# A change to a kernel

A Trainium2 kernel in raw Bass for eight cores. Each change is traced through the code before it is run; then its result is given, and at the end why.

## The inputs

From the reference program:

~~~python
D_MODEL = 1024
BATCH = 1
SEQ = 2048
DEPTH = 1
MIX_WIDTH = D_MODEL
CONV_WIDTH = MIX_WIDTH // 2
SSM_WIDTH = MIX_WIDTH - CONV_WIDTH
CONV_KERNEL = 31
SSM_GROUP = 16
SSM_GROUPS = SSM_WIDTH // SSM_GROUP
SSM_STATE = 64
IN_COLS = 2 * CONV_WIDTH + SSM_WIDTH
FFN_HIDDEN = ((8 * D_MODEL + 3 * 256 - 1) // (3 * 256)) * 256
DT_MIN = 1e-3
DT_MAX = 1e-1
NORM_EPS = 1e-6
kernel_name = "hybrid_conformer_s5_parallel_encoder"
_drawn_inputs = setup_inputs
def setup_inputs(seed: int = 0) -> dict:
    key = jax.random.key(seed)
    ks = jax.random.split(key, 24)
    f32 = jnp.float32
    L2 = (DEPTH, 2)
    def nrm(k, shape, scale):
        return jax.random.normal(k, shape, f32) * scale
    def gain(k, shape):
        return 1.0 + 0.05 * jax.random.normal(k, shape, f32)
    n_idx = jnp.arange(SSM_STATE, dtype=f32)
    a_im_base = jnp.broadcast_to(math.pi * n_idx, L2 + (SSM_GROUPS, SSM_STATE))
    return {
        "x": jax.random.normal(ks[0], (BATCH, SEQ, D_MODEL), f32),
        "mix_norm_pre": gain(ks[1], (DEPTH, D_MODEL)),
        "mix_norm_post": gain(ks[2], (DEPTH, D_MODEL)),
        "w_in": nrm(ks[3], (DEPTH, D_MODEL, IN_COLS), D_MODEL ** -0.5),
        "conv_dw_w": nrm(ks[4], (DEPTH, CONV_KERNEL, CONV_WIDTH), CONV_KERNEL ** -0.5),
        "conv_dw_b": nrm(ks[5], (DEPTH, CONV_WIDTH), 0.02),
        "conv_ln_g": gain(ks[6], (DEPTH, CONV_WIDTH)),
        "conv_ln_b": nrm(ks[7], (DEPTH, CONV_WIDTH), 0.02),
        "ssm_a_re": -0.5 + 0.01 * jax.random.normal(ks[8], L2 + (SSM_GROUPS, SSM_STATE), f32),
        "ssm_a_im": a_im_base + 0.01 * jax.random.normal(ks[9], L2 + (SSM_GROUPS, SSM_STATE), f32),
        "ssm_log_dt": jax.random.uniform(ks[10], L2 + (SSM_GROUPS,), f32, math.log(DT_MIN), math.log(DT_MAX)),
        "ssm_b_re": nrm(ks[11], L2 + (SSM_GROUPS, SSM_STATE, SSM_GROUP), (2 * SSM_GROUP) ** -0.5),
        "ssm_b_im": nrm(ks[12], L2 + (SSM_GROUPS, SSM_STATE, SSM_GROUP), (2 * SSM_GROUP) ** -0.5),
        "ssm_c_re": nrm(ks[13], L2 + (SSM_GROUPS, SSM_GROUP, SSM_STATE), (2 * SSM_STATE) ** -0.5),
        "ssm_c_im": nrm(ks[14], L2 + (SSM_GROUPS, SSM_GROUP, SSM_STATE), (2 * SSM_STATE) ** -0.5),
        "ssm_d": nrm(ks[15], (DEPTH, SSM_WIDTH), 1.0),
        "ssm_glu_w": nrm(ks[16], (DEPTH, SSM_WIDTH, SSM_WIDTH), SSM_WIDTH ** -0.5),
        "ssm_glu_b": nrm(ks[17], (DEPTH, SSM_WIDTH), 0.02),
        "w_out": nrm(ks[18], (DEPTH, MIX_WIDTH, D_MODEL), MIX_WIDTH ** -0.5),
        "ffn_norm_pre": gain(ks[19], (DEPTH, D_MODEL)),
        "ffn_norm_post": gain(ks[20], (DEPTH, D_MODEL)),
        "ffn_w_gate": nrm(ks[21], (DEPTH, D_MODEL, FFN_HIDDEN), D_MODEL ** -0.5),
        "ffn_w_up": nrm(ks[22], (DEPTH, D_MODEL, FFN_HIDDEN), D_MODEL ** -0.5),
        "ffn_w_down": nrm(ks[23], (DEPTH, FFN_HIDDEN, D_MODEL), FFN_HIDDEN ** -0.5),
    }
def setup_inputs(seed=0):
    import zlib
    import numpy as np
    out = dict(_drawn_inputs(seed))
    spreads = {}
    factors = {'conv_ln_b': 4.017,
     'ssm_a_re': 200.0,
     'ssm_glu_b': 8.0,
     'ssm_a_im': 34.608,
     'ssm_log_dt': 37.296,
     'ssm_b_re': 48.248,
     'ssm_b_im': 48.28,
     'ssm_c_re': 47.488,
     'ssm_c_im': 48.432}
    for name, (base, spread) in spreads.items():
        noise = np.random.default_rng([zlib.crc32(name.encode()), seed]).standard_normal(out[name].shape)
        drawn = base * np.exp(spread * noise) if base else spread * noise
        out[name] = __import__('jax').numpy.asarray(drawn.astype(out[name].dtype))
    for name, factor in factors.items():
        out[name] = (out[name] * factor).astype(out[name].dtype)
    return out
~~~

## The kernel

This version passes the check below. Parts that the changes do not touch are left out, as marked.

~~~python
import math
from contextlib import ExitStack
import concourse.bass as bass
from concourse import mybir
F32 = mybir.dt.float32
F32R = mybir.dt.float32r
I32 = mybir.dt.int32
ALU = mybir.AluOpType
ACT = mybir.ActivationFunctionType
P = 128
CORES = 8
EPS = 1e-6
# ... lines 13 to 15 left out
CH = 8
GQ = 8
# ... lines 18 to 21 left out
HALO = 16
UB = 512
# ... lines 24 to 35 left out
def hybrid_encoder(nc, t):
# ... lines 37 to 39 left out
    TOK, D = x_own.shape
    KD = D // P
    NT = TOK // P
    TAPS, CT = CONV_TAPS, D // 2 // P
    CW = CT * P
    G, H = GROUPS, GROUP
    NP_ = P // 2
    T = x_rows.shape[0]
    NC = T // CH
    OC = TOK // CH
    RC = NC - OC
    NSUP = RC // SUP
    NBLK = T // UB
    CIN = TOK + 2 * HALO
# ... lines 54 to 76 left out
    with ExitStack() as ctx:
        def sb(name, shape, dt=F32, scope=ctx):
            return scope.enter_context(nc.sbuf_tensor(name, shape, dt))
        def sem(name):
            return ctx.enter_context(nc.semaphore(name))
        def sems(name, n):
            return [sem(f"{name}{i}") for i in range(n)]
        def over(*layouts):
            made, sizes = [], []
            for layout in layouts:
                size = 0
                with ExitStack() as scope:
                    for name, shape, *dt in layout:
                        made.append(scope.enter_context(nc.sbuf_tensor(name, shape, *(dt or [F32]))))
                        size += -(-math.prod(shape[1:]) // 8) * 8
                sizes.append(size)
            sb("under_" + layouts[0][0][0], [P, max(sizes)])
            return made
        ident = sb("ident", [P, P])
        mean_w = sb("mean_w", [P, P])
# ... lines 97 to 119 left out
        epsc = sb("epsc", [P, 1])
# ... lines 121 to 137 left out
        u_own = sb("u_own", [P, G, OC])
# ... lines 139 to 143 left out
        br_t = cst[:, 0:3 * G].rearrange("p (g n) -> p g n", n=OC // RUN - 1)
        pt = sb("pt", [P, GQ, H, CH])
        sup = sb("sup", [P, 2, G, NSUP])
        b_in, own_rstd, m_in, sg = over(
            [("b_in", [P, 2, G, H])], [("own_rstd", [P, CIN])], [("m_in", [P, CH, P])],
            [("sg", [P, CT, TOK])])
        sw, gp_mix, gp_ffn = over([("sw", [P, 2, G, OC + 1])], [("gp_mix", [P, D]), ("gp_ffn", [P, D])])
        pv, pvi, pw, g12, t1, t2, chunk_pw, _, ci_t, cr_t, xb, z_ch = over(
# ... lines 152 to 154 left out
            [("xb", [P, NT, D]), ("z_ch", [P, CT, TOK])])
        g1, g2 = g12[:, 0:G * H], g12[:, G * H:2 * G * H]
        gg_even, bb, pe, s_sb, z_tok = over(
            [("gg_even", [P, 2, GQ, H, CH]), ("bb", [P, 2, G, H]), ("pe", [P, 2, G, CH])],
            [("s_sb", [P, 2, 2, GQ, PAIR])],
            [("z_tok", [P, G // GR, P])])
        gg = lambda q: (gg_even, gg_odd)[q % 2]
# ... lines 162 to 174 stand in the diff
        raw_landed = sems("raw_landed", RAW)
        raw_used = sems("raw_used", RAW)
        w_landed = sems("w_landed", XPB)
        c_landed = sems("c_landed", CT)
        shifted = sems("shifted", SLOTS)
        whi_done, split_done, used = sems("whi_done", RING), sems("split_done", RING), sems("used", RING)
        x_hi_done, x_lo_done, x_used = sems("x_hi_done", XR), sems("x_lo_done", XR), sems("x_used", XR)
        rows_landed = sems("rows_landed", 2)
        names = """table_loaded small_in w_first x_first consts_in ident_zero ident_ready pool_consts row_squares hid_up squares std_ready diag_made
# ... lines 184 to 192 stand in the diff
        s = {n: sem(n) for n in names.split()}
        u_landed = sems("u_landed", 2)
        def freed(n):
            kind, i = stream[n]
            step = 2 * i + 1
            if kind == "x":
                if step < KD:
                    return x_used[step % XR], step // XR + 1
                return x_lo_done[step % XR], (step - KD) // XR + 1
# ... lines 202 to 211 left out
        def done(i):
            if i < W_FFN:
                return s["conv_rows_done"], i - (W_FFN - RING) + 1
            return used[i % RING], (i - W_FFN) // RING + 1
        out_slot = lambda k: (W_FFN + k) % RING
        def weights_of_u_used(kk):
            step = STEPS - KD + 2 * kk + 1
# ... lines 219 to 224 left out
        def _(sp):
            def store_u(b):
                for m in range(CT):
                    sp.wait_ge(s["u_evac"], CT * b + m + 1)
                    sp.dma_start(u_d[b, m * GQ:(m + 1) * GQ].rearrange("g h j c -> (g h) (j c)"), u_st[:, m, :])\
                        .then_inc(s["u_stored"], 16)
            def load_u(unit):
                pair, q = divmod(unit, QUARTERS)
                sp.wait_ge(s["u_stored"], 16 * CT * 2 * (pair + 1))
                if unit >= 2:
                    sp.wait_ge(s["st_ready"], 4 * (unit - 1))
                for half in range(2):
                    sp.dma_start(u_sb[:, unit % 2, :, half * BC:(half + 1) * BC],
                                 u_d[2 * pair + half, q * GQ:(q + 1) * GQ].rearrange("g h j c -> (h j) g c"))\
                        .then_inc(u_landed[unit % 2], 16)
            def load_own_u():
                sp.dma_start(u_own[:], u_d[0, :, :, :, 0:OC].rearrange("g h j c -> (h j) g c"))\
                    .then_inc(s["u_own_in"], 16)
# ... lines 243 to 257 left out
            def load_toeplitz(q):
                sp.wait_ge(s["lag0_stored"], 16 * QUARTERS)
                if q:
                    sp.wait_ge(s["m_laid"], q)
                else:
                    sp.wait_ge(s["own_normed"], KD)
                for j in range(CH):
                    sp.dma_start(m_in[:, j], t_d[q, :, CH - 1 - j:2 * CH - 1 - j].rearrange("h j n -> h j n"))\
                        .then_inc(s["m_landed"], 16)
            def shift_columns(c):
                sp.wait_ge(s["c_done"], c + 1)
                if c >= SLOTS:
                    sp.wait_ge(s["conv_pe"], c - SLOTS + 1)
                for by in range(SH):
                    for q in range(SH):
                        sp.dma_start(cin_sh[by * LANES:(by + 1) * LANES, c % SLOTS, q, :],
                                     cin[q * LANES:(q + 1) * LANES, c, TAP0 + by:TAP0 + by + SPAN])\
                            .then_inc(shifted[c % SLOTS], 16)
            def load_residual():
                sp.wait_ge(s["scanned"], QUARTERS)
                for n in range(NT):
                    sp.dma_start(xb[:, n, :], x_own[n * P:(n + 1) * P, :]).then_inc(s["xb_landed"], 16)
                sp.wait_ge(s["xy_laid"], 2 * QUARTERS)
                for gain, n in ((gp_mix, "mix_norm_post"), (gp_ffn, "ffn_norm_post")):
                    sp.dma_start(gain[:], t[n][0].partition_broadcast(P)).then_inc(s["gp_in"], 16)
            load = lambda to, of: sp.dma_start(to, of).then_inc(s["consts_in"], 16)
            def load_w(kk):
                sp.dma_start(w_s[:, kk, :], w_units[W_U + kk]).then_inc(w_landed[kk], 16)
            def load_out_c(k):
                slot = out_slot(k)
                sp.wait_ge(*weights_of_u_used(slot))
                sp.dma_start(w_c[:, slot, :], w_units[W_OUT_C + k]).then_inc(c_landed[k], 16)
            def load_out_s(k):
                slot = out_slot(k)
                sp.wait_ge(s["conv_pe"], CT)
                sp.dma_start(w_s[:, slot, :], w_units[W_OUT_S + k]).then_inc(w_landed[slot], 16)
            beside = {("x", 0): (lambda: load_w(1),), ("x", 1): (lambda: load_w(2),),
                      ("x", 2): (lambda: load_w(3),),
                      ("x", 3): (lambda: load(b_in[:], t["s5_b"][:]), lambda: load(cc[:, 0:2], t["s5_c"][:]),
                                 lambda: load(dd[:].rearrange("p g h -> p (g h)"), t["s5_d"][:])),
                      ("x", 10): (lambda: store_u(0),), ("x", 13): (lambda: store_u(1), lambda: load_u(0), lambda: load_u(1)),
                      ("x", 15): (lambda: load_u(2), lambda: store_u(2)), ("w", 4): (lambda: load_u(3),),
# ... lines 300 to 311 stand in the diff
            for n, (kind, i) in enumerate(stream):
                units = x_units if kind == "x" else w_units
                if n >= RAW:
                    sp.wait_ge(*freed(n - RAW))
# ... lines 316 to 321 left out
            for n in range(2 * NT):
                cols = slice(n % 2 * 512, (n % 2 + 1) * 512)
                sp.wait_ge(s["rows_added"], 2 * NT + n + 1)
                sp.dma_start(out[n // 2 * P:(n // 2 + 1) * P, cols], xb[:, n // 2, cols]).then_inc(s["out_stored"], 16)
            sp.wait_ge(s["out_stored"], 32 * NT)
        def gg_product(engine, q, o, n, c):
            qg = slice(GQ * q, GQ * q + GQ)
            shape = [P, GQ, H, CH]
            return engine.tensor_tensor(o, pe[:, n, qg, :].unsqueeze(2).broadcast_to(shape),
                                        bb[:, c, qg, :].unsqueeze(3).broadcast_to(shape), ALU.mult)
        whole = slice(0, P)
        def step(engine, link_, cur, prev, level, gs, o, b1, b2, shape):
            pr = qr_t[:, level:level + 1, gs]
            pi = qi_t[:, level, :, gs]
            if len(shape) == 4:
                pr, pi = pr.unsqueeze(3), pi.unsqueeze(3)
            link_(engine.tensor_tensor(b1, prev, pr.broadcast_to(shape), ALU.mult), False)
            link_(engine.tensor_tensor(b2, prev[:, ::-1], pi.broadcast_to(shape), ALU.mult))
# ... lines 340 to 342 left out
        def fold_unit(engine, link_, unit, b1, b2, levels):
# ... lines 344 to 347 left out
            if levels[0] == LEVELS - 1:
                engine.wait_ge(s["st_evac"], st_evacs(2 * unit + 1, 1))
            for level in levels:
                half = n << level
                cur, prev = runs[:, :, :, SUP * n - half:], runs[:, :, :, SUP * n - 2 * half:SUP * n - half]
                of = lambda a: a.rearrange("p a g n -> p a (g n)")[:, :, 0:GQ * half]\
# ... lines 354 to 372 left out
        def low_part(engine, i):
            n = place["w", i]
            engine.wait_ge(whi_done[i % RING], splits(i))
            engine.tensor_tensor(w_lo[:, i % RING, :], raw[:, n % RAW, :], w_hi[:, i % RING, :].bitcast(F32),
                                 ALU.subtract).then_inc(split_done[i % RING], 1)
# ... lines 378 to 392 left out
        def _(pool):
            split_lo = lambda i: low_part(pool, i)
            pool.memset(ident[:], 0.0).then_inc(s["ident_zero"], 1)
# ... lines 396 to 398 left out
            pool.memset(mean_w[:], 1.0 / CW).then_inc(s["pool_consts"], 1)
            pool.memset(epsc[:], EPS).then_inc(s["pool_consts"], 1)
# ... lines 401 to 412 left out
            def chain(ins):
                chained[0] += 1
                ins.then_inc(s["pool_chain"], 1)
                pool.wait_ge(s["pool_chain"], chained[0])
# ... lines 417 to 470 left out
            def carry_powers():
# ... lines 472 to 481 left out
                fwd, bwd = slice(0, NP_), slice(NP_, P)
                for to, of in ((cr_t, ci_t[:, 0]), (ci_t[:, 0], ci_t[:, 1])):
                    for parts, slots, at in ((fwd, slice(0, NSUP), 0), (bwd, slice(4, NSUP), 0), (bwd, slice(0, 4), 3)):
                        n = slots.stop - slots.start
                        of_sup = mask[parts, slots].unsqueeze(1).broadcast_to([NP_, G, n])
                        product(to[parts, :, at:at + n], of[parts, :, slots], of_sup)
# ... lines 488 to 490 left out
            pool.wait_ge(s["step_powers"], 1)
# ... lines 492 to 494 left out
            pool.sem_inc(s["powers_made"], 1)
            start_powers()
            carry_powers()
            pool.sem_inc(s["powers_made"], 1)
            pool.wait_ge(s["lane_ready"], 1)
            pool.wait_ge(s["lag0_stored"], 16 * QUARTERS)
            pool.wait_ge(s["u_evac"], CT * NBLK)
            shape = [P, STRIDES * SH, LANES]
# ... lines 503 to 516 stand in the diff
                split_lo(i)
        @block.scalar
        def _(act):
            def scale_w(n):
                i, cols = n // 2, slice(n % 2 * UB, (n % 2 + 1) * UB)
                act.wait_ge(*((s["w_first"], 16) if n == 0 else (w_landed[i], 16)))
                act.activation(w_s[:, i, cols], w_s[:, i, cols], ACT.Copy, scale=g_mix[:, n:n + 1])\
                    .then_inc(s["scaled_done"], 1)
                act.wait_ge(s["scaled_done"], n + 1)
                act.activation(w_hi[:, i, cols], w_s[:, i, cols], ACT.Copy).then_inc(whi_done[i], 1)
            def split_hi(i):
# ... lines 528 to 530 left out
                act.activation(w_hi[:, i % RING, :], raw[:, n % RAW, :], ACT.Copy).then_inc(whi_done[i % RING], 1)
            def x_hi_step(n):
                at = place["x", n // 2]
                act.wait_ge(raw_landed[at % RAW], 16 * (at // RAW + 1))
                if n >= KD + XR:
                    act.wait_ge(x_used[n % XR], n // XR)
                act.activation(x_hi[:, n % XR, :], raw[:, at % RAW, n % 2 * UB:(n % 2 + 1) * UB], ACT.Copy)\
# ... lines 538 to 552 left out
            def copy_bc(i):
# ... lines 554 to 556 left out
                act.activation(rstd_bc[:], ps[:, 4, :], ACT.Copy).then_inc(s["bc_copied"], 1)
            def evacuate_u(b, tiles=range(CT)):
                if b:
                    act.wait_ge(s["u_stored"], 16 * CT * b)
                for m in tiles:
# ... lines 562 to 566 left out
                    act.activation(u_st[:, m, :], ps[:, m, :], ACT.Copy).then_inc(s["u_raw"], 1)
            def evacuate_e(q):
                for r in range(4):
                    act.wait_ge(s["et_ready"], 4 * q + r + 1)
                    g0 = GQ * q + 4 * (r % 2)
                    act.activation(ef[:, r // 2, g0:g0 + 4, :], ps[:, 6 + r % 2, :].rearrange("p (g n) -> p g n", g=4),
                                   ACT.Copy).then_inc(s["e_evac"], 1)
# ... lines 574 to 584 left out
            def evacuate_states(r):
# ... lines 586 to 589 left out
                if unit >= 2:
                    act.wait_ge(s["folded"], unit - 1)
# ... lines 592 to 594 left out
                for ri in range(2):
                    act.wait_ge(s["st_ready"], 2 * r + ri + 1)
# ... lines 597 to 600 left out
                    act.activation(to[0:NP_], far[0:NP_], ACT.Copy).then_inc(s["st_evac"], 1)
                    act.activation(to[NP_:P, :, ::-1, ::-1], far[NP_:P], ACT.Copy).then_inc(s["st_evac"], 1)
                    if first:
                        act.activation(sw[0:NP_, ri, g_own, 1:OC + 1], v[0:NP_, :, 0:OC], ACT.Copy)\
                            .then_inc(s["st_evac"], 1)
                        act.activation(sw[NP_:P, ri, g_own, OC:0:-1], v[NP_:P, :, 0:OC], ACT.Copy)\
                            .then_inc(s["st_evac"], 1)
# ... lines 608 to 614 left out
            def load_columns():
                act.wait_ge(s["squares"], 4 * NBLK)
# ... lines 617 to 619 left out
            def load_table(func, col):
                act.activation(std[:, col:col + 1], epsc[:, 0:1], func).then_inc(s["table_loaded"], 1)
# ... lines 622 to 650 left out
            def gate_conv(m):
                i = W_VG + 2 * m + 1
                act.wait_ge(*direct_done(i))
                if m >= 2:
                    act.wait_ge(s["c_done"], m - 1)
                act.activation(sig[:, m % 2, :], ps[:, 2 * (m % 2) + 1, 0:CIN], ACT.Sigmoid)\
                    .then_inc(s["sig_done"], 1)
            def lay_m(q):
                if q == 0:
                    act.wait_ge(s["conv_pe"], CT)
                act.wait_ge(s["m_landed"], 16 * CH * (q + 1))
                act.activation(m_sb[:, GQ * q:GQ * q + GQ, :].rearrange("p g (h j) -> p g h j", j=CH),
                               m_in[:].rearrange("p j (g h) -> p g h j", g=GQ), ACT.Copy).then_inc(s["m_laid"], 1)
            def evacuate_conv(c):
                act.wait_ge(s["conv_pe"], c + 1)
                act.activation(cv[:, c, :], ps[:, 4 + c % 2, 0:TOK], ACT.Identity,
                               bias=conv_b[:, c:c + 1]).then_inc(s["conv_done"], 1)
            def lay_xy(q):
                gs = slice(GQ * q, GQ * q + GQ)
                act.wait_ge(s["scanned"], q + 1)
                act.activation(x_y[0:NP_, :, gs, :], sw[0:NP_, :, gs, 0:OC], ACT.Copy).then_inc(s["xy_laid"], 1)
                act.activation(x_y[NP_:P, :, gs, :], sw[NP_:P, :, gs, OC - 1::-1], ACT.Copy).then_inc(s["xy_laid"], 1)
# ... lines 673 to 680 left out
            evacuate_conv(1)
            gate_conv(3)
            evacuate_states(12)
            evacuate_conv(2)
# ... lines 685 to 705 stand in the diff
            lay_xy(1)
            lay_m(3)
            load_table(ACT.Gelu_apprx_tanh, 11)
# ... lines 709 to 715 left out
            act.activation(z_by_j[:, 0:CH // 2], ps[:, 6, :].rearrange("p (j k c) -> p j k c", j=CH // 2, k=CT),
                           ACT.Copy).then_inc(s["z_placed"], 1)
            load_table(ACT.Sigmoid, 12)
            for k in range(CT):
                act.wait_ge(s["glu_ready"], 2 * (k // 2) + 2)
                act.activation(sg[:, k, :], ps[:, 4 + k // 2, (k % 2) * TOK:(k % 2 + 1) * TOK], ACT.Sigmoid,
                               bias=glu_b[:, k:k + 1]).then_inc(s["gate_done"], 1)
            load_table(ACT.Sqrt, 14)
            for i in (W_FFN, W_FFN + 1):
                split_hi(i)
            def rms_of_product(n, col, bank, before, ready, made):
                for a in range(2):
                    act.wait_ge(*made[a])
                    act.activation(sinks[n][:, a * 512:(a + 1) * 512], ps[:, bank + a, :], ACT.Square,
# ... lines 730 to 754 left out
            for m in range(FT):
# ... lines 756 to 759 left out
                act.activation(act_t[:, m % 2, :], ps[:, 2 * (m % 2), 0:TOK], ACT.Silu).then_inc(s["silu_h"], 1)
# ... lines 761 to 769 left out
        def _(v):
            made = [0]
            def link(ins, wait=True):
                made[0] += 1
                ins.then_inc(s["dve_chain"], 1)
                if wait:
                    v.wait_ge(s["dve_chain"], made[0])
# ... lines 777 to 797 left out
            def low_x(n):
                at = place["x", n // 2] % RAW
                v.wait_ge(x_hi_done[n % XR], (n - KD) // XR + 1)
                v.tensor_tensor(x_lo[:, n % XR, :], raw[:, at, n % 2 * UB:(n % 2 + 1) * UB],
                                x_hi[:, n % XR, :].bitcast(F32), ALU.subtract).then_inc(x_lo_done[n % XR], 1)
            def low_w(n):
                i, cols = n // 2, slice(n % 2 * UB, (n % 2 + 1) * UB)
                v.wait_ge(whi_done[i], n % 2 + 1)
                v.wait_ge(x_used[n % XR], n // XR + 1)
                v.tensor_tensor(w_lo[:, i, cols], w_s[:, i, cols], w_hi[:, i, cols].bitcast(F32),
                                ALU.subtract).then_inc(split_done[i], 1)
# ... lines 809 to 867 left out
            def discretise_3():
# ... lines 869 to 878 left out
                v.sem_inc(s["step_powers"], 1)
# ... lines 880 to 885 left out
            def add_d():
                v.wait_ge(s["cq_ready"], 6)
                v.wait_ge(s["lag0_ready"], 1)
                v.tensor_tensor(l0[:].rearrange("p q g h -> p (q g h)"), ps[0:H, 5, :],
                                dd[:].rearrange("p g h -> p (g h)"), ALU.add).then_inc(s["l_evac"], 1)
# ... lines 891 to 904 left out
            def output_matrices(q, ri):
# ... lines 906 to 908 left out
                else:
                    v.wait_ge(s["st_ready"], 4 * (QUARTERS + q - 2 + 1))
                for product in range(3 * ri, 3 * ri + 3):
                    f_part(v, link, q, product, pt[:])
                if ri:
                    v.sem_inc(s["f_ready"], 1)
# ... lines 915 to 922 left out
            def scale_u(i):
                v.wait_ge(s["bc_copied"], i + 1)
                for m in range(CT):
                    v.wait_ge(s["u_raw"], CT * i + m + 1)
                    v.tensor_tensor(u_st[:, m, :], u_st[:, m, :], rstd_bc[:], ALU.mult).then_inc(s["u_evac"], 1)
# ... lines 928 to 932 left out
            def left_rstd():
                v.wait_ge(s["bc_copied"], NBLK)
# ... lines 935 to 949 left out
            def fold_rest(unit):
                sum_unit(v, link, unit, t1[:], t2[:])
                v.sem_inc(s["folded"], 1)
            def scan_runs(steps):
                v.wait_ge(s["st_evac"], st_evacs(ROUNDS // 2 - 1, 1))
# ... lines 955 to 967 left out
            def scan_quarter(q):
# ... lines 969 to 979 left out
                link(v.tensor_tensor(b1, b1, b2, ALU.add))
                link(v.tensor_reduce(sw[:, :, gs, 0], b1, mybir.AxisListType.X, ALU.add))
                b1, b2 = scratch_of(2, GQ, OC // RUN - 1)
                shape = [P, 2, GQ, OC // RUN - 1]
                first = sw[:, :, gs, 0:1]
                to = sw[:, :, gs, RUN:OC:RUN]
                link(v.tensor_tensor(b1, first.broadcast_to(shape), br_t[:, gs].unsqueeze(1).broadcast_to(shape), ALU.mult),
                     False)
                link(v.tensor_tensor(b2, first[:, ::-1].broadcast_to(shape), bi_t[:, :, gs], ALU.mult))
                link(v.tensor_tensor(b1, b1, b2, ALU.add))
                link(v.tensor_tensor(to, to, b1, ALU.add))
                b1, b2 = scratch_of(2, GQ, OC // RUN, RUN - 1)
                shape = [P, GQ, OC // RUN, RUN - 1]
                runs = sw[:, :, gs, 0:OC].rearrange("p a g (i k) -> p a g i k", k=RUN)
                first, to = runs[:, :, :, :, 0:1], runs[:, :, :, :, 1:RUN]
                for ri in range(2):
                    link(v.tensor_tensor(b1[:, ri], first[:, ri].broadcast_to(shape),
                                         ar_t[:, gs, 1:RUN].unsqueeze(2).broadcast_to(shape), ALU.mult), False)
                for ri in range(2):
                    link(v.tensor_tensor(b2[:, ri], first[:, 1 - ri].broadcast_to(shape),
                                         ai_t[:, ri, gs, 1:RUN].unsqueeze(2).broadcast_to(shape), ALU.mult), ri == 1)
                flat = lambda b: b.rearrange("p a b c d -> p (a b c d)")
                link(v.tensor_tensor(flat(b1), flat(b1), flat(b2), ALU.add))
                for ri in range(2):
                    link(v.tensor_tensor(to[:, ri], to[:, ri], b1[:, ri], ALU.add), ri == 1)
                v.sem_inc(s["scanned"], 1)
            def gate_conv(m):
# ... lines 1007 to 1012 stand in the diff
            v.tensor_reduce(lane[:], ident[:].rearrange("p (b n) -> p n b", b=SH), mybir.AxisListType.X, ALU.add)\
                .then_inc(s["lane_ready"], 1)
            discretise_1()
# ... lines 1016 to 1050 left out
            v.wait_ge(s["powers_made"], 1)
# ... lines 1052 to 1062 left out
            fold_rest(0)
            fold(1)
            low_x(30)
            fold_rest(1)
# ... lines 1067 to 1072 left out
            fold_rest(2)
            fold(3)
            fold_rest(3)
            gate_conv(0)
            scan_runs(range(1, RUN // 2))
            gate_conv(1)
            scan_runs(range(RUN // 2, RUN))
# ... lines 1080 to 1087 stand in the diff
            fold(5)
# ... lines 1089 to 1098 stand in the diff
            fold(7)
            fold_rest(7)
            scan_quarter(3)
            v.wait_ge(s["zt_ready"], 2)
# ... lines 1103 to 1108 left out
            def residual(n, col, bank, gain, before, ready, last=False):
                halves = [slice(a * 512, (a + 1) * 512) for a in range(2)]
                def with_gain(a):
                    v.wait_ge(s["row_squares"], before + a + 1)
                    if a == 0:
                        v.tensor_scalar(part[:, col:col + 1], ssq[:, 2 * col:2 * col + 1], 1.0 / D, EPS, ALU.mult, ALU.add)\
# ... lines 1115 to 1121 left out
                link(v.reciprocal(rstd[:, col:col + 1], std[:, col:col + 1]))
                for a, cols in enumerate(halves):
# ... lines 1124 to 1126 left out
                    v.scalar_tensor_tensor(out=xb[:, n, cols], in0=tmp[:, n, cols], scalar=rstd[:, col:col + 1],
                                           in1=xb[:, n, cols], op0=ALU.mult, op1=ALU.add).then_inc(s["rows_added"], 1)
# ... lines 1129 to 1154 left out
        def _(pe_):
# ... lines 1156 to 1208 left out
            def project_u(n):
# ... lines 1210 to 1213 left out
                pe_.wait_ge(x_lo_done[n % XR], (n - KD) // XR + 1)
                for m in range(CT):
                    if kd == 0 and b:
                        pe_.wait_ge(s["u_raw"], CT * (b - 1) + m + 1)
                    cols = u_cols(kd, m)
# ... lines 1219 to 1241 left out
            def chunk_states(r):
# ... lines 1243 to 1246 left out
                for ri in range(2):
                    if r:
                        pe_.wait_ge(s["st_evac"], st_evacs(r - 1, ri))
# ... lines 1250 to 1252 left out
                    last.then_inc(s["st_ready"], 1)
# ... lines 1254 to 1275 left out
            def project_columns(i, bank, first):
                direct_ready(i)
                w = raw[:, place["w", i] % RAW, :].rearrange("p (k m) -> p k m", k=KD)
                for k in range(KD):
                    if first:
                        pe_.wait_ge(s["own_normed"], k + 1)
                    last = pe_.matmul(ps[:, bank, 0:CIN], w[:, k], cols[:, k, :], start=k == 0, stop=k == KD - 1)
                last.then_inc(direct_done(i)[0], 1)
            def value_gate(m, w):
                if m >= 2:
                    pe_.wait_ge(s["c_done"], m - 1)
                elif m == 1:
                    pe_.wait_ge(s["u_raw"], CT * NBLK)
                elif m == 0:
                    pe_.wait_ge(s["u_raw"], CT * (NBLK - 1) + 2)
                project_columns(W_VG + 2 * m + w, 2 * (m % 2) + w, m == 0 and w == 0)
            def convolve(c):
                if c == 0:
                    pe_.wait_ge(s["bc_copied"], NBLK)
                    pe_.wait_ge(s["l_evac"], 1)
                elif c >= 2:
                    pe_.wait_ge(s["conv_done"], c - 1)
                pe_.wait_ge(s["taps_laid"], c + 1)
                pe_.wait_ge(shifted[c % SLOTS], 16 * SH * SH * (c // SLOTS + 1))
                for j in range(STRIDES):
                    for q in range(SH):
                        last = pe_.matmul(ps[q * LANES:(q + 1) * LANES, 4 + c % 2, 0:TOK],
# ... lines 1303 to 1313 stand in the diff
            value_gate(1, 0)
            chunk_states(8)
            value_gate(1, 1)
            chunk_states(9)
# ... lines 1318 to 1322 left out
            value_gate(3, 0)
            convolve(1)
            value_gate(3, 1)
            chunk_states(12)
# ... lines 1327 to 1336 stand in the diff
                    toks = slice(n * P, (n + 1) * P)
                    halves = by_halves and n == NT - 1
                    steps = sorted(((a, j) for j in range(len(units)) for a in range(2)),
                                   key=lambda step: step if halves else step[::-1])
                    for a, j in steps:
# ... lines 1342 to 1346 left out
                        cols = slice(a * 512, (a + 1) * 512)
                        last = split_product(ps[:, base + 2 * n + a, :],
                                             (w_hi[:, i % RING, cols], w_lo[:, i % RING, cols]),
# ... lines 1350 to 1356 left out
            def conv_rows(k):
                pe_.wait_ge(c_landed[k], 16)
                pe_.wait_ge(s["silu_done"], k + 1)
                for n in range(NT):
                    for a in range(2):
                        last = pe_.matmul(ps[:, 2 * n + a, :], cv[:, k, n * P:(n + 1) * P], w_c[:, out_slot(k), a * 512:(a + 1) * 512],
                                          start=k == 0, stop=False)
                last.then_inc(s["conv_rows_done"], 1)
            def ssm_rows():
                for n in range(NT):
                    for k in range(CT):
# ... lines 1368 to 1373 left out
                        if n == NT - 1:
                            last.then_inc(s["ssm_rows_done"], 1)
                    if n == 0:
                        last.then_inc(s["mixed_ready"], 1)
            pe_.wait_ge(s["st_evac"], st_evacs(ROUNDS - 1, 1))
            pe_.wait_ge(s["u_own_in"], 16)
            def y_round(r):
                q = r // 2
                pe_.wait_ge(s["xy_laid"], 2 * (q + 1))
                pe_.wait_ge(s["f_ready"], q + 1)
                pe_.wait_ge(s["m_laid"], q + 1)
                place_, g0 = f_at[q]
                quad = lambda n: ps[OC * n:OC * (n + 1), 4 + r // 4, r % 4 * P:(r % 4 + 1) * P]
                for n in range(GR):
                    pe_.matmul(quad(n), u_own[:, GR * r + n, :], m_sb[:, GR * r + n, :], start=True, stop=False)
                for ri in range(2):
                    for n in range(GR):
                        g = GR * r + n
                        last = pe_.matmul(quad(n), x_y[:, ri, g, :], place_[:, ri, g0 + g % GQ, :], start=False,
# ... lines 1393 to 1395 left out
            def transpose_z():
                pe_.wait_ge(s["z_done"], 2)
                z = z_tok[:].rearrange("p r (h j) -> p j (r h)", j=CH)
                for j in range(CH):
                    last = pe_.transpose(ps[:, 6 + j // 4, j % 4 * P:(j % 4 + 1) * P], z[:, j], ident[:])
                    if j % 4 == 3:
                        last.then_inc(s["zt_ready"], 1)
            for k in range(CT):
                conv_rows(k)
            pe_.wait_ge(s["conv_done"], CT)
            for r in range(G // GR):
                y_round(r)
            transpose_z()
            for m in range(CT):
# ... lines 1410 to 1412 left out
                outs = slice((m % 2) * P, (m % 2 + 1) * P)
                for k in range(CT):
                    if m == 0 and k == 0:
                        pe_.wait_ge(s["z_placed"], 2)
                    last = pe_.matmul(ps[:, 4 + m // 2, (m % 2) * TOK:(m % 2 + 1) * TOK], w[:, k, outs], z_ch[:, k, :],
# ... lines 1418 to 1420 left out
            for n in range(NT):
                pe_.wait_ge(s["x1_ready"], n + 1)
                for bank in range(4):
                    for k in (bank, bank + 4):
                        at = k // 4 * TOK + n * P
# ... lines 1426 to 1432 left out
            for m in range(FT):
                if m >= 2:
                    pe_.wait_ge(s["hid_made"], m - 1)
                for w in range(2):
                    project(W_FFN + 2 * m + w, 2 * (m % 2) + w, TOK, (lambda k: pe_.wait_ge(s["lo2_done"], k + 1)) if m == 0 and w == 0 else None)
# ... lines 1438 to 1510 left out
~~~

## The check

Each version is built for the chip and then run in the instruction-level simulator with its race detector on. The run must end, and the outputs must be finite and agree with the reference within bounds. A version can fail by a data race, a semaphore race, a deadlock, NaN or inf, wrong values, a read of memory that it has not written, or a refusal by the build. The simulator fills memory that was never written with NaN and refuses most reads of bytes that still belong to an earlier tile.

## Change 1, to the kernel above

~~~diff
--- before.py
+++ after.py
@@ -162,13 +162,14 @@
         u_sb = sb("u_sb", [P, 2, GQ, PAIR])
         rows, x_cols, cin, cv, sig = over([("rows", [P, 2, D])], [("x_cols", [P, KD, CIN])],
                                           [("cin", [P, CT, CIN]), ("cv", [P, CT, TOK]), ("sig", [P, 2, CIN])])
-        x_hi, x_lo, power_tmp, bi_t, _, u_st, t_hi, t_lo, cols, x_y = over(
+        x_hi, x_lo, power_tmp, bi_t, _, u_st, t_hi, t_lo, cols, x_y, _, less_mean, minus_mean = over(
             [("x_hi", [P, XR, UB], F32R), ("x_lo", [P, XR, UB], F32R),
              ("power_tmp", [P, 2, P]), ("bi_t", [P, 2, G, OC // RUN - 1]), ("beside_t", [P, 64]), ("u_st", [P, CT, UB])],
             [("t_hi", [P, KD, TOK], F32R), ("t_lo", [P, KD, TOK], F32R)],
-            [("cols", [P, KD, CIN]), ("x_y", [P, 2, G, OC])])
+            [("cols", [P, KD, CIN]), ("x_y", [P, 2, G, OC]), ("where_bi_t", [P, 256]), ("less_mean", [P, P]),
+             ("minus_mean", [P, P])])
         sq = cin[:, :, 0:TOK]
-        ln_std, ln_mean, ln_rstd = sig[:, 0, 0:TOK], sig[:, 1, 0:TOK], sig[:, 1, 0:TOK]
+        ln_std, ln_rstd = sig[:, 0, 0:TOK], sig[:, 1, 0:TOK]
         z_by_j = z_ch[:].rearrange("p k (c j) -> p j k c", j=CH)
         ps = ctx.enter_context(nc.psum_tensor("ps", [P, 8, 512], F32))
         bank2 = lambda b: ps[:, b:b + 2, :].rearrange("p a n -> p (a n)")
@@ -184,9 +185,9 @@
             bc_ready bc_copied u_ready u_raw u_evac u_stored dve_chain act_chain angle_ready trig_ready scaled_done
             gg_made et_ready e_evac cq_zero cq_ready l_ready l_raw lt_ready lf_done lag0_ready l_evac t_stored t_placed lag0_stored
             m_landed m_laid columns_in own_rstd own_normed
-            u_own_in st_ready st_evac folded sig_done c_done lane_ready taps_laid conv_pe conv_done mean_ready mean_copied
-            dev_done conv_rows_done ssm_rows_done
-            sq_done var_ready lstd_ready lrstd_ready norm_done silu_done step_powers pool_chain powers_made scanned xy_laid f_ready
+            u_own_in st_ready st_evac folded sig_done c_done lane_ready taps_laid conv_pe conv_done less_mean_ready dev_made
+            conv_rows_done ssm_rows_done
+            sq_done var_ready lstd_ready norm_done silu_done step_powers pool_chain powers_made scanned xy_laid f_ready
             y_ready z_done zt_ready z_placed glu_ready gate_done s_done
             xb_landed gp_in mixed_ready mix_std x1_std tmp_made rows_added x1_ready part_ready
             tp2_ready hi2_done lo2_done silu_h hid_made hid_hi_done down_ready ffn_std out_stored"""
@@ -300,12 +301,12 @@
                       ("w", 6): (load_own_u, store_responses),
                       ("w", 7): (store_lag0, lambda: store_u(3), lambda: load_u(4), lambda: load_u(5)),
                       ("w", 10): (lambda: shift_columns(0),), ("w", 11): (lambda: shift_columns(1),),
-                      ("w", 12): (lambda: load_u(6), lambda: load_out_c(0)),
-                      ("w", 13): (lambda: shift_columns(2), lambda: load_out_c(1)),
-                      ("w", 22): (lambda: load_out_c(2), lambda: load_u(7)),
-                      ("w", 23): (lambda: shift_columns(3), lambda: load_toeplitz(0), lambda: load_out_c(3),
-                                  lambda: load_toeplitz(1), *(lambda k=k: load_out_s(k) for k in range(CT)),
-                                  lambda: load_toeplitz(2), lambda: load_toeplitz(3), load_residual)}
+                      ("w", 12): (lambda: load_u(6), lambda: shift_columns(2)),
+                      ("w", 13): (lambda: load_u(7), lambda: shift_columns(3), lambda: load_toeplitz(0),
+                                  *(lambda k=k: load_out_c(k) for k in range(CT))),
+                      ("w", 22): (lambda: load_toeplitz(1),),
+                      ("w", 23): (lambda: load_toeplitz(2), lambda: load_toeplitz(3),
+                                  *(lambda k=k: load_out_s(k) for k in range(CT)), load_residual)}
             sp.dma_start(w_s[:, 0, 0:UB], w_units[W_U][:, 0:UB]).then_inc(s["w_first"], 16)
             sp.dma_start(raw[:, 0, 0:UB], x_units[0][:, 0:UB]).then_inc(s["x_first"], 16)
             sp.dma_start(w_s[:, 0, UB:D], w_units[W_U][:, UB:D]).then_inc(w_landed[0], 16)
@@ -503,14 +504,10 @@
             for c in range(CT):
                 pool.tensor_tensor(taps[:, c], conv_w[:, c].unsqueeze(2).broadcast_to(shape),
                                    lane[:].unsqueeze(1).broadcast_to(shape), ALU.mult).then_inc(s["taps_laid"], 1)
-            pool.wait_ge(s["mean_copied"], 1)
-            for k in range(CT):
-                pool.tensor_tensor(cv[:, k, :], cv[:, k, :], ln_mean, ALU.subtract).then_inc(s["dev_done"], 1)
-            pool.wait_ge(s["lrstd_ready"], 1)
-            pool.wait_ge(s["dev_done"], CT)
-            for k in range(CT):
-                pool.wait_ge(s["sq_done"], k + 1)
-                pool.tensor_tensor(cv[:, k, :], cv[:, k, :], ln_rstd, ALU.mult).then_inc(s["norm_done"], 1)
+            pool.wait_ge(s["u_stored"], 16 * CT * NBLK)
+            pool.tensor_scalar(minus_mean[:], mean_w[:], -1.0, None, ALU.mult).then_inc(s["less_mean_ready"], 1)
+            pool.wait_ge(s["less_mean_ready"], 1)
+            pool.tensor_tensor(less_mean[:], ident[:], minus_mean[:], ALU.add).then_inc(s["less_mean_ready"], 1)
             pool.wait_ge(s["ssm_rows_done"], CT)
             pool.wait_ge(s["x1_ready"], NT)
             for i in range(W_FFN, NW):
@@ -685,21 +682,19 @@
             evacuate_states(13)
             evacuate_conv(3)
             load_table(ACT.Sqrt, 9)
-            act.wait_ge(s["mean_ready"], 1)
-            act.activation(ln_mean, ps[:, 0, 0:TOK], ACT.Copy).then_inc(s["mean_copied"], 1)
+            lay_m(0)
             for k in range(CT):
-                act.wait_ge(s["dev_done"], k + 1)
-                act.activation(sq[:, k, :], cv[:, k, :], ACT.Square).then_inc(s["sq_done"], 1)
+                act.wait_ge(s["dev_made"], k + 1)
+                act.activation(sq[:, k, :], ps[:, k, 0:TOK], ACT.Square).then_inc(s["sq_done"], 1)
             act.wait_ge(s["var_ready"], 1)
-            act.activation(ln_std, ps[:, 0, TOK:2 * TOK], ACT.Sqrt, bias=epsc[:, 0:1]).then_inc(s["lstd_ready"], 1)
+            act.activation(ln_std, ps[:, 4, 0:TOK], ACT.Sqrt, bias=epsc[:, 0:1]).then_inc(s["lstd_ready"], 1)
             evacuate_states(14)
-            lay_m(0)
+            lay_m(1)
             evacuate_states(15)
             lay_xy(0)
-            lay_m(1)
             load_table(ACT.Silu, 10)
             for k in range(CT):
-                act.wait_ge(s["norm_done"], k + 1)
+                act.wait_ge(s["norm_done"], k // 2 + 1)
                 act.activation(cv[:, k, :], cv[:, k, :], ACT.Silu, scale=ln_g[:, k:k + 1], bias=ln_b[:, k:k + 1])\
                     .then_inc(s["silu_done"], 1)
             lay_m(2)
@@ -1007,6 +1002,12 @@
                 v.wait_ge(s["sig_done"], m + 1)
                 v.tensor_tensor(cin[:, m, :], ps[:, 2 * (m % 2), 0:CIN], sig[:, m % 2, :], ALU.mult)\
                     .then_inc(s["c_done"], 1)
+            def normalise_conv():
+                v.wait_ge(s["lstd_ready"], 1)
+                link(v.reciprocal(ln_rstd, ln_std))
+                for k in (0, 2):
+                    v.tensor_tensor(cv[:, k:k + 2, :], ps[:, k:k + 2, 0:TOK],
+                                    ln_rstd.unsqueeze(1).broadcast_to([P, 2, TOK]), ALU.mult).then_inc(s["norm_done"], 1)
             v.wait_ge(s["pool_consts"], 3)
             v.wait_ge(s["ident_ready"], 1)
             v.wait_ge(s["small_in"], 16)
@@ -1080,8 +1081,8 @@
             gate_conv(2)
             local_starts()
             fold(4)
+            fold_rest(4)
             gate_conv(3)
-            fold_rest(4)
             v.wait_ge(s["powers_made"], 2)
             scan_quarter(0)
             output_matrices(2, 0)
@@ -1089,10 +1090,9 @@
             fold_rest(5)
             scan_quarter(1)
             output_matrices(2, 1)
+            normalise_conv()
             fold(6)
             fold_rest(6)
-            v.wait_ge(s["lstd_ready"], 1)
-            v.reciprocal(ln_rstd, ln_std).then_inc(s["lrstd_ready"], 1)
             output_matrices(3, 0)
             output_matrices(3, 1)
             scan_quarter(2)
@@ -1303,11 +1303,20 @@
                                           taps[:, c, j * SH + q, :], cin_sh[:, c % SLOTS, q, SH * j:SH * j + TOK],
                                           start=j == 0, stop=j == STRIDES - 1)
                 last.then_inc(s["conv_pe"], 1)
-            def moments(of, cols, done_, made):
+            def centre():
+                pe_.wait_ge(s["c_done"], CT)
+                pe_.wait_ge(s["less_mean_ready"], 2)
+                pe_.wait_ge(s["conv_done"], CT)
                 for k in range(CT):
-                    pe_.wait_ge(done_, k + 1)
-                    last = pe_.matmul(ps[:, 0, cols], mean_w[:], of(k), start=k == 0, stop=k == CT - 1)
-                last.then_inc(made, 1)
+                    for n in range(CT):
+                        last = pe_.matmul(ps[:, k, 0:TOK], less_mean[:] if n == k else minus_mean[:], cv[:, n, :],
+                                          start=n == 0, stop=n == CT - 1)
+                    last.then_inc(s["dev_made"], 1)
+            def variance():
+                for k in range(CT):
+                    pe_.wait_ge(s["sq_done"], k + 1)
+                    last = pe_.matmul(ps[:, 4, 0:TOK], mean_w[:], sq[:, k, :], start=k == 0, stop=k == CT - 1)
+                last.then_inc(s["var_ready"], 1)
             chunk_states(7)
             for w in range(2):
                 value_gate(0, w)
@@ -1327,10 +1336,9 @@
             convolve(2)
             chunk_states(13)
             convolve(3)
-            pe_.wait_ge(s["c_done"], CT)
-            moments(lambda k: cv[:, k, :], slice(0, TOK), s["conv_done"], s["mean_ready"])
+            centre()
             chunk_states(14)
-            moments(lambda k: sq[:, k, :], slice(TOK, 2 * TOK), s["sq_done"], s["var_ready"])
+            variance()
             chunk_states(15)
             def rows_product(units, first, total, base, act_of, ready, tile_made, by_halves=False):
                 for n in range(NT):
~~~

### Trace

1. The diff, in order.
 - The `over` group with `x_hi` gains `where_bi_t`, `less_mean` and `minus_mean` after `x_y`; `ln_mean` goes.
 - The semaphores for mean, deviation and `lrstd_ready` go; `less_mean_ready` and `dev_made` come.
 - SP side tasks at w12, w13, w22 and w23 are reordered.
 - Pool loses subtraction and normalisation and builds `minus_mean` and `less_mean`.
 - ScalarE squares out of PSUM banks 0 to 3, takes the variance from bank 4, moves `lay_m(0)` and `lay_m(1)` earlier, and has `Silu` wait for `norm_done` at `k // 2 + 1`.
 - VectorE gains `normalise_conv` (PSUM to `cv`) and moves `fold_rest(4)` ahead of `gate_conv(3)`.
 - TensorE replaces `moments` by `centre` (banks 0 to 3) and `variance` (bank 4).

2. Do the new matrices overwrite live bytes? TOK = 256, CIN = 288, G = 32, OC = 32. The last layout holds `cols` 8*288 = 2304 words and `x_y` 2*32*32 = 2048, so `where_bi_t` starts at word 4352, `less_mean` at 4608 and `minus_mean` at 4736, ending at 4864. In the first layout the rearrangement of `cst[:, 0:3 * G]` implies OC//RUN-1 = 3, so `bi_t` is 192 words and `beside_t` 64: 256 together, like `where_bi_t`. XR is left out; the name and the size agree with `bi_t` at 4352 (XR = 4), which puts the matrices on the first 256 words of `u_st`. That layout is 6656 words, so nothing grows. `t_hi` and `t_lo` end at 4096.

3. Is `u_st` finished by then? Pool already waits for `u_evac` at CT * NBLK = 16, and adds `pool.wait_ge(s["u_stored"], 16 * CT * NBLK)`, which is 256, the total of four `store_u` calls. The last reader has landed, and `store_u(3)` sits at w7, ahead of anything needing the matrices.

4. Is the construction sound? `minus_mean` reads `mean_w`, Pool's own memset. VectorE waits for `pool_consts` at 3 before raising `lane_ready`, which Pool awaits, so the memset is complete. The product raises `less_mean_ready` to 1, Pool waits for 1, and the sum raises it to 2, which `centre` awaits. Both operands are SBUF. The matrix I - 1/512 on the diagonal block and -1/512 elsewhere is symmetric, so the transposed stationary operand gives cv minus its mean.

5. Can the SP order stall? At w12 `load_u(6)` waits for `st_ready` 20 (round 9), then `shift_columns(2)` for `c_done` 3. At w13 `load_u(7)` needs 24, meaning round 11, whose unit 5 was loaded at w7. `shift_columns(3)` needs `c_done` 4. VectorE reaches `gate_conv(3)` after `fold_rest(4)`, which needs only rounds 8 and 9. ScalarE reaches it after `evacuate_conv(1)`, whose columns come at w11. Round 12 uses the unit loaded at w12. `lay_m(0)` needs `load_toeplitz(0)` at w13, and `lay_m(1)` needs the one at w22, waiting for `m_laid` 1, which `lay_m(0)` gives. Toeplitz loads 2 and 3 wait for `m_laid` 2 and 3, from `lay_m(1)` and `lay_m(2)`; neither ScalarE step waits on the later side tasks. No cycle appears in the printed lines; RAW and SLOTS are left out.

6. Could `normalise_conv` close a cycle with the state rounds? It waits for `lstd_ready`. Before that ScalarE must finish rounds 12 and 13, which need `folded` 5, given by `fold_rest(4)`. Rounds 14 and 15 need `folded` 6, given by `fold_rest(5)`, ahead of `normalise_conv`. It does not.

7. Are banks 0 to 3 free for `centre`? It waits for `c_done` 4, and each of those products follows `sig_done`, so both readers of the gate banks have finished. `conv_done` 4 frees bank 4 for `variance`. While TensorE writes bank k+1, ScalarE squares bank k after `dev_made` k+1. `sq` lies on `cin`, whose shifted copies ended before `convolve(3)` could run.

8. Is `cv` safe against the write? `normalise_conv` overwrites it after `lstd_ready`, hence after `var_ready`. The `variance` matmuls follow `centre`, and the Trainium skill's TensorE page states that matmuls start and complete in program order. So all reads of `cv` by `centre` are over. `ln_rstd` overwrites `ln_std` in place, and `link` makes the products wait for it.

9. Who next writes banks 0 to 3? `conv_rows(0)` runs `for n in range(NT)` and `for a in range(2)` into `ps[:, 2 * n + a, :]`, so with NT = 2 it writes banks 0, 1, 2 and 3, all with `start=k == 0`. Its waits are `c_landed[0]` and `silu_done` at 1. What does `silu_done` 1 prove? `Silu` for k = 0 waits for `norm_done` at 0 // 2 + 1 = 1. `normalise_conv` raises it to 1 after `ps[:, 0:2]` and to 2 only after `ps[:, 2:4]`. So `silu_done` 1 proves that banks 0 and 1 were read; it says nothing of banks 2 and 3.

10. Does another wait cover the second product? Between `chunk_states(15)` and `conv_rows(0)` TensorE waits for `st_evac` of round 15 and `u_own_in`. Round 15 needs `folded` 6, raised before `normalise_conv`. `u_own_in` belongs to w6. `c_landed[0]` follows `load_out_c(0)`, which waits for no normalisation. ScalarE between `lstd_ready` and the first `Silu` waits for `scanned` 1 in `lay_xy(0)`, also earlier on VectorE. The `norm_done` 2 wait first reaches TensorE through `silu_done` 3, in `conv_rows(2)`, after `conv_rows(0)` has written banks 2 and 3.

11. Does the later order of issue help? VectorE issues the second product right after the first, and `Silu` plus four matmuls on banks 0 and 1 take time, so values may well come out right. That is timing, not an ordering. The Trainium skill's PSUM page requires a semaphore guard per bank and quadrant between a TensorE write and a VectorE read, and none exists here. The replaced code read no bank 2 or 3 in this phase, so its per-tile wait needed no such cover.

12. Other places: `Silu` k = 2 and 3 wait for `norm_done` 2, correctly. Bank 4 is rewritten by `y_round`, after `silu_done` 4 and so after the square root. The forecast is a data race between VectorE's read of banks 2 and 3 in the second product and the matmuls of `conv_rows(0)` into them, unordered on every schedule. The remaining doubt is whether the detector flags it when the timing keeps the two apart.

Verdict before the run: it fails with a data race (chance of passing: 12 in 100).

### Result

The version failed with a data race.

~~~text
PsumBankConflict: PSUM bank conflict (core 0): PE WRITE(ps) and the earlier DVE READ(ps) both use PSUM bank 2, partitions 0-31, and nothing orders them: the earlier instruction is DVE instruction #374 and engine PE is only synchronized with DVE instructions through #373.
Prior Instruction I-2397 : DVE TensorTensor out=[dt.float32@cv_set+512:[[1024, 128], [1, 512]]] in=[dt.float32@ps_set+1024:[[4096, 128], [512, 2], [1, 256]], dt.float32@sig_set+288:[[576, 128], [0, 2], [1, 256]]] op=AluOpType.mult  update:S[norm_done]++1
Current Instruction I-3785 :  PE Matmult out=[dt.float32@ps_set+1024:[[4096, 128], [1, 512]]] in=[dt.float32@w_c_set+2048:[[4096, 128], [1, 512]], dt.float32@cv_set+128:[[1024, 128], [1, 128]]] start_tensor_calc=True stop_tensor_calc=False tile_size=(128, 128) tile_position=(0, 0) 
~~~

## Trying a fix

Steps 9 to 12 found it. DVE #374 is the second `normalise_conv` product, reading banks 2 and 3. The write to bank 2 is `conv_rows(0)` at n = 1, a = 0. PE is synchronized only through #373, the first product, by way of `silu_done` 1.

~~~diff
--- before.py
+++ after.py
@@ -1367,4 +1367,6 @@
                 pe_.wait_ge(s["silu_done"], k + 1)
                 for n in range(NT):
+                    if k == 0:
+                        pe_.wait_ge(s["norm_done"], n + 1)
                     for a in range(2):
                         last = pe_.matmul(ps[:, 2 * n + a, :], cv[:, k, n * P:(n + 1) * P], w_c[:, out_slot(k), a * 512:(a + 1) * 512],
~~~

`conv_rows(0)` writes banks 0 and 1 after `norm_done` 1, and banks 2 and 3 after `norm_done` 2, so each pair follows its VectorE read. VectorE raises both counts without waiting for `conv_rows`, so no cycle arises, and no space or increment is added. Later k use the same banks behind these writes in TensorE order. The remaining risk is a second fault that the first hid, in the reordered loads or the reused storage. Chance of passing: 88 in 100.

The patched version passed the check.

The run confirms that the patch cures the fault; it was not run on a chip. The new wait asks for `n + 1`: at n = 0 it repeats what `silu_done` 1 already proves, and at n = 1 it adds the missing order for banks 2 and 3. Banks 0 and 1 may still be written before the second product ends. Having the first `Silu` wait for `norm_done` 2 would also do, but would give up that overlap.

## Why change 1 failed

The rule is in the Trainium skill's PSUM page: accesses of two engines to one bank and quadrant need a semaphore guard. Before the change the mean and the variance used bank 0 only, and `silu_done` implied both reads.

A chip has the hazard too: by that page an overlap raises `PSUM_COLLISION` and corrupts reads, and an early matmul would overwrite unread deviations.

The trace in hindsight. The forecast was right. Steps 9 and 10 decided it.

Step 11 is false where it says "four matmuls on banks 0 and 1". `conv_rows(0)` issues NT * 2 = 4 matmuls in all, two of them on banks 0 and 1, so the third already writes bank 2. The finding stands without it.

Step 8 is false where it says that `ln_rstd` overwrites `ln_std` in place: the diff puts `ln_std` at `sig[:, 0, 0:TOK]` and `ln_rstd` at `sig[:, 1, 0:TOK]`. The wait that `link` adds is still what orders the products after the reciprocal.

Step 2 took the value of XR from the fit of the layout, and step 5 left RAW and SLOTS open. Those lines are left out; the patched version ran with the same layout and the same SP order and passed. The failing run settles step 12's doubt: the detector does report the pair. Bank 3 had the same gap, which the message does not name; the wait at n = 1 covers it as well.

To carry over. When a change lets one instruction read two PSUM banks and halves the semaphore's count, check that the wait guarding the next matmul into each of those banks reaches the increment of the last reader, not only the first.
